# A change to a kernel

A Trainium2 kernel in Tile for eight cores. Each change is traced through the code before it is run; then its result is given, and at the end why.

## The inputs

From the reference program:

~~~python
D_MODEL = 2048
BATCH = 1
SEQ = 512
DEPTH = 1
CHUNK = 64
Q_BLOCK = 128
HEAD_DIM = 64
N_HEADS_DIFF = D_MODEL // (4 * HEAD_DIM)
N_HEADS_SB = D_MODEL // (4 * HEAD_DIM)
N_HEADS_CH = D_MODEL // (4 * HEAD_DIM)
DIFF_WIDTH = N_HEADS_DIFF * 2 * HEAD_DIM
SB_WIDTH = N_HEADS_SB * HEAD_DIM
CH_WIDTH = N_HEADS_CH * HEAD_DIM
MIX_WIDTH = DIFF_WIDTH + SB_WIDTH + CH_WIDTH
QKV_WIDTH = 3 * MIX_WIDTH
LEFT_CHUNKS = 8
BAND = (LEFT_CHUNKS + 1) * CHUNK
MAX_REL = 128
N_REL = (CHUNK - 1) + MAX_REL + 1
D_FF = 5632
CONV_WIDTH = 3
NORM_EPS = 1e-6
SUBLN_EPS = 1e-5
kernel_name = 'hybrid_chunk_causal_diff_sb_band_encoder'
_drawn_inputs = setup_float32
def setup_float32(seed: int = 0) -> dict:
    key = jax.random.key(0)
    ks = jax.random.split(key, 20)
    def nrm(k, shape, scale):
        return jax.random.normal(k, shape, jnp.float32) * scale
    def gain(k, shape):
        return 1.0 + nrm(k, shape, 0.05)
    return {
        'x': nrm(ks[0], (BATCH, SEQ, D_MODEL), 1.0),
        'attn_norm': gain(ks[1], (DEPTH, D_MODEL)),
        'w_qkv': nrm(ks[2], (DEPTH, D_MODEL, QKV_WIDTH), D_MODEL ** -0.5),
        'lambda_q1': nrm(ks[3], (DEPTH, HEAD_DIM), 0.1),
        'lambda_k1': nrm(ks[4], (DEPTH, HEAD_DIM), 0.1),
        'lambda_q2': nrm(ks[5], (DEPTH, HEAD_DIM), 0.1),
        'lambda_k2': nrm(ks[6], (DEPTH, HEAD_DIM), 0.1),
        'diff_subln': gain(ks[7], (DEPTH, 2 * HEAD_DIM)),
        'sb_norm': gain(ks[8], (DEPTH, N_HEADS_SB, HEAD_DIM)),
        'rel_bias': nrm(ks[9], (DEPTH, N_HEADS_CH, N_REL), 0.2),
        'ch_norm': gain(ks[10], (DEPTH, N_HEADS_CH, HEAD_DIM)),
        'w_o': nrm(ks[11], (DEPTH, MIX_WIDTH, D_MODEL), MIX_WIDTH ** -0.5),
        'ffn_norm': gain(ks[12], (DEPTH, D_MODEL)),
        'w_gate': nrm(ks[13], (DEPTH, D_MODEL, D_FF), D_MODEL ** -0.5),
        'w_up': nrm(ks[14], (DEPTH, D_MODEL, D_FF), D_MODEL ** -0.5),
        'conv_w': nrm(ks[15], (DEPTH, CONV_WIDTH, D_FF), CONV_WIDTH ** -0.5),
        'conv_b': nrm(ks[16], (DEPTH, D_FF), 0.02),
        'w_down': nrm(ks[17], (DEPTH, D_FF, D_MODEL), D_FF ** -0.5),
        'final_norm': gain(ks[18], (D_MODEL,)),
    }
def setup_float32(seed=0):
    import zlib
    import numpy as np
    out = dict(_drawn_inputs(seed))
    spreads = {}
    factors = {'lambda_q1': 4.379,
     'lambda_k1': 3.175,
     'lambda_q2': 64.0,
     'sb_norm': 2.939,
     'ch_norm': 2.73,
     'conv_b': 6.856,
     'diff_subln': 4.242,
     'ffn_norm': 3.115}
    for name, (base, spread) in spreads.items():
        noise = np.random.default_rng([zlib.crc32(name.encode()), seed]).standard_normal(out[name].shape)
        drawn = base * np.exp(spread * noise) if base else spread * noise
        out[name] = jnp.asarray(drawn.astype(out[name].dtype))
    for name, factor in factors.items():
        out[name] = (out[name] * factor).astype(out[name].dtype)
    return out
def setup_inputs():
    return {k: jnp.asarray(v).astype(jnp.bfloat16) for k, v in setup_float32(0).items()}
~~~

## The kernel

This version passes the check below. Parts that the changes do not touch are left out, as marked.

~~~python
import numpy as np
import concourse.bass as bass
from concourse import mybir
BF = mybir.dt.bfloat16
F32 = mybir.dt.float32
ACT = mybir.ActivationFunctionType
ALU = mybir.AluOpType
AX = mybir.AxisListType
GROUPS = [list(range(8))]
CORES = ("core_a", "core_b", "hbm")
NEG = -30000.0
def input_shard_spec():
    return {
        "w_o": (None, None, CORES),
        "w_gate": (None, None, CORES),
        "w_up": (None, None, CORES),
        "w_down": (None, None, CORES),
        "conv_w": (None, None, CORES),
        "conv_b": (None, CORES),
        "sb_norm": (None, CORES, None),
        "ch_norm": (None, CORES, None),
        "rel_bias": (None, CORES, None),
# ... lines 23 to 25 left out
def _alibi_table():
    p = np.arange(128)[:, None]
    j = np.arange(512)[None, :]
    dist = np.abs(p - j + 384).astype(np.float32)
    tab = np.stack([-(2.0 ** (-(h + 1))) * dist for h in range(8)]).astype(np.float32)
    mask = (j - 384) // 64 > p // 64
    tab = np.where(mask[None], np.float32(NEG), tab)
    return tab.reshape(8 * 128, 512)
class Timeline:
    def __init__(self):
        self.busy = []
    def reserve(self, at, dur):
        pos = 0
        for n, (b, e) in enumerate(self.busy):
            if at + dur <= b:
                pos = n
                break
            at = max(at, e)
        else:
            pos = len(self.busy)
        self.busy.insert(pos, (at, at + dur))
        return at + dur
def interleave(chains, banks, hop=0.2):
    now, free, events = 0.0, banks, {}
    engines = {e: Timeline() for e in "VAP"}
    live = [[g, 0.0, next(g)] for g in chains]
    while live:
        moved = True
        while moved:
            moved = False
            for c in list(live):
                while c[2] is not None and c[2][0] != "burst":
                    kind, arg = c[2][0], c[2][1]
                    if kind == "wait":
                        if arg not in events:
                            break
                        c[1] = max(c[1], events[arg])
                    elif kind == "take":
                        spare = c[2][3] if len(c[2]) > 2 and c[2][2] not in events else 0
                        if free < arg + spare or c[1] > now:
                            break
                        free -= arg
                        c[1] = now
                    elif kind == "give":
                        free += arg
                    elif kind == "set":
                        events[arg] = c[1] + (c[2][2] if len(c[2]) > 2 else 0.0)
                    elif kind == "ops":
                        last = None
                        for e, d in arg:
                            c[1] = engines[e].reserve(c[1] + (hop if e != last else 0.0), d)
                            last = e
                        c[1] += hop
                    c[2] = next(c[0], None)
                    moved = True
                if c[2] is None:
                    live.remove(c)
        if not live:
            break
        ready = [c for c in live if c[2][0] == "burst"]
        c = next((c for c in ready if c[1] <= now), None)
        if c is None:
            later = [c[1] for c in live if c[2][0] == "burst" or c[2][0] == "take" and c[1] > now]
            assert later, [c[2] for c in live]
            now = min(later)
            continue
        now = max(now, c[1]) + c[2][1]
        c[1] = now
        c[2] = next(c[0], None)
        if c[2] is None:
            live.remove(c)
def kernel(tc, ins, outs):
    nc = tc.nc
    PE, DVE, SC, PL, SP = nc.tensor, nc.vector, nc.scalar, nc.gpsimd, nc.sync
    pid = SP.partition_id()
    pid_g = PL.partition_id()
    out = outs[0][0]
    x = ins["x"][0]
    alibi_dram = nc.inline_tensor(_alibi_table(), name="alibi_table")
    relrow_dram = nc.dram_tensor("relrow_scratch", [1, 640], BF)
    SC.preload_act_table_set("natural_log_exp_and_others")
    P = tc.sbuf_pool(name="persist", bufs=1)
    pp = P.__enter__()
    psA_cm = tc.psum_pool(name="ps", bufs=1)
    ps = psA_cm.__enter__()
    def bank(shape, dt=F32, name="pb"):
        return ps.tile(shape, dt, tag="bank", bufs=8, name=name)
    wo = pp.tile([128, 16, 256], BF, name="wo")
    wgu = pp.tile([128, 16, 1408], BF, name="wgu")
    wd = pp.tile([128, 8, 5, 256], BF, name="wd")
    wd6 = pp.tile([128, 4, 256], BF, name="wd6")
    ygd = [pp.tile([128, 8, 256], BF, name=f"ygd{h}") for h in range(2)]
    ygs = [pp.tile([128, 8, 256], BF, name=f"ygs{h}") for h in range(2)]
    xg = [[pp.tile([128, 8, 256 + 4 * m], BF, name=f"xg{h}_{m}") for m in range(2)] for h in range(2)]
    x1T = pp.tile([128, 2, 512], BF, name="x1T")
    xsend = [[pp.tile([128, 256 + 4 * m], BF, name=f"xsend{h}_{m}") for m in range(2)] for h in range(2)]
    ph1_cm = tc.sbuf_pool(name="ph1", bufs=1)
    p1 = ph1_cm.__enter__()
    w1 = p1.tile([128, 16, 2, 3, 64], BF, name="w1")
    w2 = p1.tile([128, 16, 3, 128], BF, name="w2")
    wd_flat = wd[:].rearrange("p r t d -> p (r t d)")
    x0 = p1.tile([128, 2, 2048], BF, name="x0")
    xs = [x0[:], wd_flat[:, 0:4096].rearrange("p (b d) -> p b d", b=2)]
    hT = [p1.tile([128, 16, 256], BF, name=f"hT{h}") for h in range(2)]
    xcol = p1.tile([128, 4, 256], BF, name="xcol")
    ones_b = pp.tile([128, 128], BF, name="ones_b")
    DVE.memset(ones_b[:], 1.0)
    ones_f = pp.tile([128, 128], F32, name="ones_f")
    DVE.memset(ones_f[:], 1.0)
    ident_f = pp.tile([128, 128], F32, name="ident_f")
    PL.affine_select(out=ident_f[:], in_=ones_f[:], pattern=[[-1, 128]], compare_op=ALU.is_equal, fill=0.0, base=0, channel_multiplier=1)
    ident = pp.tile([128, 128], BF, name="ident")
    DVE.tensor_copy(ident[:], ident_f[:])
    anti = pp.tile([128, 128], BF, name="anti")
    PL.affine_select(out=anti[:], in_=ones_f[:], pattern=[[1, 128]], compare_op=ALU.is_equal, fill=0.0, base=-127, channel_multiplier=1)
    anti96 = pp.tile([96, 96], BF, name="anti96")
    PL.affine_select(out=anti96[:], in_=ones_f[0:96, 0:96], pattern=[[1, 96]], compare_op=ALU.is_equal, fill=0.0, base=-95, channel_multiplier=1)
    nones = pp.tile([128, 128], BF, name="nones")
    DVE.memset(nones[:], -1.0)
    negU = pp.tile([128, 128], BF, name="negU")
    PL.affine_select(out=negU[:], in_=nones[:], pattern=[[-1, 128]], compare_op=ALU.is_ge, fill=0.0, base=0, channel_multiplier=1)
    ones_d = pp.tile([128, 128], BF, name="ones_d")
    DVE.memset(ones_d[:], 1.0 / 128)
    ones_s = pp.tile([128, 128], BF, name="ones_s")
# ... lines 150 to 152 left out
    onec = pp.tile([128, 1], BF, name="onec")
    DVE.memset(onec[:], 1.0)
    nhalf = pp.tile([128, 2], F32, name="nhalf")
    DVE.memset(nhalf[:], -0.5)
    eps6 = pp.tile([128, 1], F32, name="eps6")
    DVE.memset(eps6[:], 1e-6)
    eps5 = pp.tile([128, 1], F32, name="eps5")
    DVE.memset(eps5[:], 1e-5)
    def load_x(h, c):
        SP.dma_start(
            out=xs[h][:, :, c * 512:(c + 1) * 512],
            in_=x[h * 256:(h + 1) * 256, c * 512:(c + 1) * 512].rearrange("(b p) d -> p b d", p=128),
        )
    wq = ins["w_qkv"][0]
    wq1 = wq[:, 3072:6144].rearrange("(k p) (s c) -> p k s c", p=128, c=512)
    wq2 = wq[:, 0:3072].rearrange("(k p) (s c) -> p k s c", p=128, c=1024)
    def load_w1(c):
        for k in range(4 * c, 4 * c + 4):
            SP.dma_start(out=w1[:, k].rearrange("p t s c -> p (t s) c"), in_=wq1[:, k, :, bass.ds(pid * 64, 64)])
    def load_w2(c):
        for k in range(4 * c, 4 * c + 4):
            SP.dma_start(out=w2[:, k], in_=wq2[:, k, :, bass.ds(pid * 128, 128)])
    grow = pp.tile([16, 128], BF, name="grow")
    SC.dma_start(out=grow[:], in_=ins["attn_norm"][0].rearrange("(k p) -> k p", p=128))
    relb = pp.tile([2, 96], BF, name="relb")
    SC.dma_start(out=relb[:], in_=ins["rel_bias"][0, 0].rearrange("(a p) -> a p", p=96))
    for c in range(4):
        load_x(0, c)
        load_x(1, c)
    for c in range(4):
        load_w1(c)
    for c in range(4):
        load_w2(c)
    alibi = pp.tile([128, 512], BF, name="alibi")
    PL.dma_start(out=alibi[:], in_=alibi_dram[bass.ds(pid_g * 128, 128), :])
    prow = pp.tile([31, 128], BF, name="prow")
    DVE.memset(prow[:], 0.0)
    PL.dma_start(out=prow[2:3, :], in_=ins["diff_subln"][0:1, :])
    PL.dma_start(out=prow[3:4, 0:64], in_=ins["sb_norm"][0, 0:1, :])
    PL.dma_start(out=prow[3:4, 64:128], in_=ins["ch_norm"][0, 0:1, :])
    lamv = pp.tile([128, 4, 64], BF, name="lamv")
    for i, n in enumerate(("lambda_q1", "lambda_k1", "lambda_q2", "lambda_k2")):
        PL.dma_start(out=lamv[:, i, :], in_=ins[n][0:1, :].broadcast_to([128, 64]))
    PL.dma_start(out=prow[4:6, :], in_=ins["ffn_norm"][0].rearrange("(a p) -> a p", p=128))
    for j in range(4):
        cv = ins["conv_w"][0, j, :] if j < 3 else ins["conv_b"][0, :]
        PL.dma_start(out=prow[6 + 5 * j:11 + 5 * j, :], in_=cv[0:640].rearrange("(t p) -> t p", p=128))
    PL.dma_start(out=prow[26:29, 0:64], in_=ins["conv_w"][0, :, 640:704])
    PL.dma_start(out=prow[29:30, 0:64], in_=ins["conv_b"][0:1, 640:704])
    gfin = pp.tile([128, 256], BF, name="gfin")
    PL.dma_start(out=gfin[:], in_=ins["final_norm"].rearrange("(o d) -> o d", o=1).broadcast_to([128, 256]))
    gcol_p = bank([128, 16], BF, name="gcol_p")
    PE.transpose(gcol_p[:], grow[:], ident[0:16, 0:16])
    gcol_f = pp.tile([128, 16], F32, name="gcol_f")
    DVE.tensor_copy(gcol_f[:], gcol_p[:])
    def cw(j, t, m):
        c = 6 + 5 * j + t if t < 5 else 26 + j
        return prm[0:m, c:c + 1]
    prm = pp.tile([128, 32], F32, name="prm")
    neglam = pp.tile([128, 1], F32, name="neglam")
    gy_f = pp.tile([128, 2], F32, name="gy_f")
    gffn_f = prm[:, 4:6]
    def lambda_column():
        lam2 = pp.tile([128, 2, 64], F32, name="lam2")
        DVE.tensor_tensor(lam2[:], lamv[:, 0:4:2, :], lamv[:, 1:4:2, :], ALU.mult)
        lams = pp.tile([128, 2], F32, name="lams")
        DVE.tensor_reduce(lams[:], lam2[:], AX.X, ALU.add)
        lame = pp.tile([128, 2], F32, name="lame")
        SC.activation(lame[:], lams[:], ACT.Exp)
        DVE.tensor_tensor(neglam[:], lame[:, 1:2], lame[:, 0:1], ALU.subtract)
        DVE.tensor_scalar(neglam[:], neglam[:], -0.2, None, ALU.add)
    def parameters(after, after2):
        prm_p = bank([128, 32], BF, name="prm_p")
        tp_ = PE.transpose(prm_p[:, 0:31], prow[:], ident[0:31, 0:31])
        tc.add_manual_dep(tp_.ins, after.ins.name, mybir.DependencyInfo(mybir.DependencyClass.NoSync, mybir.DependencyReason.DATA), reason="order")
        DVE.tensor_copy(prm[:, 0:31], prm_p[:, 0:31])
        DVE.tensor_scalar(gy_f[:, 0:1], prm[:, 2:3], 0.8, None, ALU.mult)
        DVE.tensor_copy(gy_f[:, 1:2], prm[:, 3:4])
    qbc = p1.tile([128, 2, 512], BF, name="qbc")
    qa = p1.tile([128, 2, 512], BF, name="qa")
# ... lines 233 to 235 left out
    kbc = p1.tile([128, 512], BF, name="kbc")
    ka = p1.tile([128, 512], BF, name="ka")
    vbc = p1.tile([128, 4, 2, 64], BF, name="vbc")
    va = p1.tile([128, 4, 128], BF, name="va")
    rb2 = [pp.tile([128, 256], F32, name=f"rb{h}") for h in range(2)]
    rst = [p1.tile([128, 2], F32, name=f"rst{h}") for h in range(2)]
    def broadcast_rows(pool, r, dst):
        rh = pool.tile([128, 2], BF, name="rh", tag="rh", bufs=2)
        DVE.tensor_copy(rh[:], r[:])
        parts = pool.tile([128, 2, 2], F32, name="rpt", tag="rpt", bufs=2)
        DVE.tensor_copy(parts[:, 0, :], rh[:])
        DVE.tensor_tensor(parts[:, 1, :], r[:], rh[:], ALU.subtract)
        dg = pool.tile([128, 2, 2, 128], BF, name="dgr", tag="dgr", bufs=1)
        for l in range(2):
            for b in range(2):
                DVE.tensor_scalar(dg[:, l, b, :], ident[:], parts[:, l, b:b + 1], None, ALU.mult)
        def finish():
            rp = bank([128, 256], name="rp")
            for l in range(2):
                PE.matmul(rp[:], ones_b[:], dg[:, l].rearrange("p b c -> p (b c)"), start=l == 0, stop=l == 1)
            DVE.tensor_copy(dst[:], rp[:])
        return finish
    def rms_x(h):
        ssq = p1.tile([128, 2], F32, name=f"ssq{h}")
        for b in range(2):
            SC.activation(wd_flat[:, 4096 + b * 2048:6144 + b * 2048], xs[h][:, b, :], ACT.Square, accum_out=ssq[:, b:b + 1])
        lg = p1.tile([128, 2], F32, name=f"lg{h}")
        SC.activation(lg[:], ssq[:], ACT.Ln, scale=1.0 / 2048, bias=eps6[:])
        SC.activation(rst[h][:], lg[:], ACT.Exp, scale=-0.5)
    def transpose_chunk(h, c):
        tp = bank([128, 4, 256], BF, name="tp")
        for j in range(4):
            for b in range(2):
                PE.transpose(tp[:, j, b * 128:(b + 1) * 128], xs[h][:, b, (4 * c + j) * 128:(4 * c + j + 1) * 128], ident[:])
        if h and c:
            for j in range(4):
                SC.activation(hT[h][:, 4 * c + j, :], tp[:, j, :], ACT.Copy, scale=gcol_f[:, 4 * c + j:4 * c + j + 1])
        else:
            DVE.tensor_tensor(hT[h][:, 4 * c:4 * c + 4, :], tp[:], gcol_f[:, 4 * c:4 * c + 4].unsqueeze(2).broadcast_to([128, 4, 256]), ALU.mult)
    def qk_steps(h, g, ks, qk):
        for k in ks:
            if g == 1:
                lq, lk = (w1[:, k, t, 0:2].rearrange("p s c -> p (s c)") for t in range(2))
            else:
                lq, lk = w2[:, k, 0, :], w2[:, k, 1, :]
            st, sp = k == 0, k == 15
            PE.matmul(qk[:, 0, :], lq, hT[h][:, k, :], start=st, stop=sp, skip_group_check=True)
            last = PE.matmul(qk[:, 1, :], lk, hT[h][:, k, :], start=False, stop=sp, skip_group_check=True)
        return last
    def v_steps(h, g, ks, vv):
        for k in ks:
            rv = w1[:, k, :, 2, :] if g == 1 else w2[:, k, 2, :]
            for b in range(2):
                PE.matmul(vv[:, 2 * h + b, :], hT[h][:, k, b * 128:(b + 1) * 128], rv, start=k == 0 and b == 0 and h == 0, stop=k == 15, skip_group_check=True)
    def qkv_evac(h, g, qk, vv):
        q, kk, v = (qbc, kbc, vbc) if g == 1 else (qa, ka, va)
        cs = slice(h * 256, h * 256 + 256)
        lo, hi = slice(0, 64), slice(64, 128)
        DVE.scalar_tensor_tensor(q[lo, 0, cs], qk[lo, 0, :], 0.125, rb2[h][lo], ALU.mult, ALU.mult)
        if g == 1:
            DVE.tensor_tensor(kk[lo, cs], qk[hi, 0, :], rb2[h][hi], ALU.mult)
            DVE.scalar_tensor_tensor(q[hi, 1, cs], qk[lo, 1, :], 0.125, rb2[h][lo], ALU.mult, ALU.mult)
            d = DVE.tensor_tensor(kk[hi, cs], qk[hi, 1, :], rb2[h][hi], ALU.mult)
        else:
            DVE.scalar_tensor_tensor(q[hi, 1, cs], qk[hi, 0, :], 0.125, rb2[h][hi], ALU.mult, ALU.mult)
            d = DVE.tensor_tensor(kk[:, cs], qk[:, 1, :], rb2[h][:], ALU.mult)
        for b in range(2):
            o = v[:, 2 * h + b]
            if g == 1:
                o = o.rearrange("p s c -> p (s c)")
            SC.activation(o, vv[:, 2 * h + b, :], ACT.Copy, scale=rst[h][:, b:b + 1])
        return d
    def qkv_tiles():
        return bank([128, 2, 256], name="qk")
    def v_tile():
        return bank([128, 4, 128], name="vv")
    def band_table():
        relc = pp.tile([96, 2], BF, name="relc")
        relc_p = bank([96, 2], BF, name="relc_p")
        PE.transpose(relc_p[:], relb[:], ident[0:2, 0:2])
        DVE.tensor_copy(relc[:], relc_p[:])
        return lambda: band_finish(relc)
    def band_finish(relc):
        relp = bank([1, 192], name="relp")
        PE.matmul(relp[:, 0:96], relc[:, 1:2], anti96[:], start=True, stop=True)
        PE.matmul(relp[:, 96:192], relc[:, 0:1], anti96[:], start=False, stop=True, skip_group_check=True)
        relrow = pp.tile([1, 640], BF, name="relrow")
        DVE.memset(relrow[:], 1.0)
        DVE.tensor_copy(relrow[:, 383:575], relp[:])
        DVE.tensor_scalar(relrow[:, 0:383], relrow[:, 0:383], relrow[:, 383:384], None, ALU.mult)
        DVE.tensor_scalar(relrow[:, 575:640], relrow[:, 575:640], relrow[:, 574:575], None, ALU.mult)
        PL.dma_start(out=relrow_dram[:, :], in_=relrow[:])
        band = pp.tile([128, 512], BF, name="band")
        src = relrow_dram[0:1, 0:512]
        PL.dma_start(out=band[:], in_=bass.AP(src.tensor, src.offset, [[1, 128], [1, 512]]))
        PL.memset(band[64:128, 448:512], NEG)
        return band
    def pv(oT, rows, cols, lhs, rhs, first):
        PE.matmul(oT[rows, 0, cols], lhs, rhs, start=first, stop=True, skip_group_check=True)
    def stick_breaking(h, oT):
# ... lines 336 to 339 left out
        def diag_off(kb):
            return where[kb][1] + (128 if kb == 2 * h + 1 and where[kb][2] == 256 else 0)
        def mask(t, kb):
            d = t[:, diag_off(kb):diag_off(kb) + 128]
            PL.affine_select(out=d, in_=d, pattern=[[1, 128]], compare_op=ALU.is_gt, fill=0.0, base=0, channel_multiplier=-1)
        def scores():
            for ti, bl in enumerate(tiles):
                W = sum(w for _, w in bl)
# ... lines 348 to 354 left out
            for ti, bl in enumerate(tiles):
                W = sum(w for _, w in bl)
                e = p1.tile([128, 512], F32, name="sbe", tag="sbe", bufs=3)
# ... lines 358 to 365 left out
        def suffix():
# ... lines 367 to 372 left out
            for ti, bl in enumerate(tiles):
                W = sum(w for _, w in bl)
# ... lines 375 to 379 left out
        def values():
            for n, (kb, w) in enumerate(blocks):
                ti, off, _ = where[kb]
                pv(oT, slice(0, 64), slice(256 - w, 256), vbc[:, kb, 0, :], aas[ti][:, off:off + w], n == 0)
        return scores, suffix, values
    def softmax_block(i, maps, table, flipm, kk, name):
        W = (i + 1) * 128
        nm = len(maps)
        negm = p1.tile([128, 2], F32, name=name + "m", tag=name + "m", bufs=2)
        ls = p1.tile([128, 2], F32, name=name + "l", tag=name + "l", bufs=2)
        e = p1.tile([128, nm, 512], BF, name=name + "e", tag=name + "e", bufs=2)
# ... lines 391 to 397 left out
        dg = p1.tile([128, 2, 128], BF, name=name + "d", tag=name + "d", bufs=2)
        pts = p1.tile([128, 512], BF, name=name + "p", tag=name + "p", bufs=2)
        def scores():
# ... lines 401 to 411 left out
            rl = p1.tile([128, 2], F32, name=name + "r", tag=name + "r", bufs=2)
# ... lines 413 to 417 left out
        def normalise():
            first = True
            for kb in range(i + 1):
                for m in range(nm):
                    PE.matmul(pt[:, kb * 128:(kb + 1) * 128], e[:, m, kb * 128:(kb + 1) * 128], dg[:, m, :], start=first, stop=True, skip_group_check=True)
                    first = False
            if nm == 2:
                DVE.tensor_copy(pts[:, :W], pt)
            else:
                SC.activation(pts[:, :W], pt, ACT.Copy)
        return scores, normalise, pts
    def attention_block(i, oT, started, diff):
        if diff:
            scores, normalise, pts = softmax_block(i, [qa[:, 0, :], qa[:, 1, :]], alibi, ident, ka, "a")
        else:
            scores, normalise, pts = softmax_block(i, [qbc[:, 1, :]], band, anti, kbc, "c")
        def values():
            cols = slice((i % 2) * 128, (i % 2) * 128 + 128)
            for kb in range(i + 1):
                w = pts[:, kb * 128:(kb + 1) * 128]
                if diff:
                    pv(oT, slice(0, 128), cols, va[:, kb, :], w, not started)
                else:
                    pv(oT, slice(64, 128), cols, vbc[:, kb, 1, :], w, not started)
                started.append(1)
        return scores, normalise, values
    def head_norm(oT, ones, eps, g, ysend):
        sq = p1.tile([128, 256], BF, name="sq", tag="sq", bufs=2)
        SC.activation(sq[:], oT[:, 0, :], ACT.Square)
        def finish():
            ss = oT[:, 1, :]
            PE.matmul(ss, ones[:], sq[:], start=False, stop=True, skip_group_check=True)
            r = p1.tile([128, 256], F32, name="rr", tag="rr", bufs=1)
            SC.activation(r[:], ss, ACT.Ln, bias=eps[:])
            SC.activation(r[:], r[:], ACT.Exp, scale=-0.5)
            DVE.scalar_tensor_tensor(ysend[:], oT[:, 0, :], g, r[:], ALU.mult, ALU.mult)
        return finish
    korder = list(range(0, 16, 2)) + list(range(1, 16, 2))
    vshared = {}
    def ffn_steps(h, t, gu, ns):
        first = None
        for n in ns:
            k = korder[n]
            xk = xg[h][k % 2][:, k // 2, 0:256]
            if t < 5:
                for i in range(2):
                    d = PE.matmul(gu[:, i, :], wgu[:, k, i * 768 + t * 128:i * 768 + (t + 1) * 128], xk, start=n == 0 and i == 0, stop=n == 15, skip_group_check=True)
            else:
                d = PE.matmul(gu[:, 0, :], wgu[:, k, 640:768], xk, start=n == 0, stop=n == 15)
            first = first or d
        return first
    def ffn_matmul(h, t):
        gu = bank([128, 2, 256], name="gu")
        first = ffn_steps(h, t, gu, range(16))
        tc.add_manual_dep(first.ins, vshared["last"].ins.name, mybir.DependencyInfo(mybir.DependencyClass.NoSync, mybir.DependencyReason.DATA), reason="order")
        return gu
    def rms_x1(h, pool):
        st = pool.tile([128, 2], F32, name="st", tag="st", bufs=2)
        DVE.tensor_reduce(st[:], xg[h][1][:, :, 256:260].rearrange("p r (l b) -> p b r l", b=2), AX.XY, ALU.add)
        DVE.tensor_scalar(st[:], st[:], 1.0 / 2048, 1e-6, ALU.mult, ALU.add)
        PL.tensor_tensor(st[:], st[:], nhalf[:], ALU.pow)
        return broadcast_rows(pool, st, rb2[h])
    ys_d = [p1.tile([128, 256], BF, name=f"ysd{h}") for h in range(2)]
    ys_s = [p1.tile([128, 256], BF, name=f"yss{h}") for h in range(2)]
    with tc.collective(replica_groups=GROUPS, shared_outs=[t[:] for t in ygd + ygs + xg[0] + xg[1]], sems=8) as cc:
        def send(dst, src, sem):
            inc = cc.remote_dma_broadcast_einops(dst[:], src[:], remote_sem=sem, repeat="R p f -> S p R f")
            cc.wait_inc(sem, inc, acquire=[dst[:]])
        class OutProj:
            def __init__(self, h):
                self.h = h
                self.sq = p1.tile([128, 2, 256], BF, name="sqx", tag="sqx", bufs=1)
                self.xo = [bank([128, 2, 256], name="xo") for _ in range(2)]
            def residual(self, m):
                for b in range(2):
                    PE.matmul(self.xo[m][:, 0, b * 128:(b + 1) * 128], xcol[:, 2 * self.h + b, m * 128:(m + 1) * 128], ident[:], start=b == 0, stop=False, skip_group_check=True)
            def heads(self, m, diff, rs):
                src, base = (ygd, 0) if diff else (ygs, 8)
                for r in rs:
                    PE.matmul(self.xo[m][:, 0, :], wo[:, base + r, m * 128:(m + 1) * 128], src[self.h][:, r, :], start=False, stop=diff and r == 7, skip_group_check=True)
            def done(self, m):
                h, xo = self.h, self.xo[m][:, 0, :]
                DVE.tensor_scalar(xsend[h][m][:, 0:256], xo, gffn_f[:, m:m + 1], None, ALU.mult)
                if m == 0:
                    send(xg[h][0], xsend[h][0], cc.sems[4 + 2 * h])
                SC.activation(self.sq[:, m, :], xo, ACT.Square)
                SC.activation(x1T[:, m, h * 256:h * 256 + 256], xo, ACT.Copy)
            def sumsq(self):
                h = self.h
                s1 = self.xo[0][:, 1, 0:2]
                for m in range(2):
                    for b in range(2):
                        self.last = PE.matmul(s1[:, b:b + 1], self.sq[:, m, b * 128:(b + 1) * 128], onec[:], start=False, stop=m == 1, skip_group_check=True)
                DVE.tensor_copy(xsend[h][1][:, 256:258], s1)
                DVE.tensor_tensor(xsend[h][1][:, 258:260], s1, xsend[h][1][:, 256:258], ALU.subtract)
                send(xg[h][1], xsend[h][1], cc.sems[5 + 2 * h])
        qk1, qk3, vv1 = qkv_tiles(), qkv_tiles(), v_tile()
        with tc.manual_schedule(engines={mybir.EngineType.PE, mybir.EngineType.DVE, mybir.EngineType.Activation}):
            transpose_chunk(0, 0)
            transpose_chunk(1, 0)
            for c in range(1, 4):
                transpose_chunk(0, c)
                transpose_chunk(1, c)
            band_rows = band_table()
            rms_x(0)
            rows = broadcast_rows(p1, rst[0], rb2[0])
            rms_x(1)
            for h, c in ((0, 0), (1, 0), (0, 1), (1, 1), (0, 2), (0, 3)):
                if (h, c) == (0, 1):
                    band = band_rows()
                if (h, c) == (0, 3):
                    rows()
                ks = range(4 * c, 4 * c + 4)
                last = qk_steps(h, 1, ks, (qk1, qk3)[h])
                v_steps(h, 1, ks, vv1)
            qkv_evac(0, 1, qk1, vv1)
        paced = []
        def pace(d, n=5):
            if len(paced) >= n:
                tc.add_manual_dep(d.ins, paced[-n].ins.name, mybir.DependencyInfo(mybir.DependencyClass.Sync, mybir.DependencyReason.DATA), reason="pace")
            paced.append(d)
        SP.dma_start(out=xcol[:], in_=x[:, bass.ds(pid * 256, 256)].rearrange("(b p) d -> p b d", p=128))
        wo_d = ins["w_o"][0]
        SP.dma_start(out=wo[:, 0:8, :], in_=wo_d[0:1024, :].rearrange("(r p) d -> p r d", p=128))
        SP.dma_start(out=wo[0:64, 8:16, :], in_=wo_d[1024:1536, :].rearrange("(r p) d -> p r d", p=64))
        SP.dma_start(out=wo[64:128, 8:16, :], in_=wo_d[1536:2048, :].rearrange("(r p) d -> p r d", p=64))
        for c in range(8):
            rows, ks = slice(c * 256, (c + 1) * 256), slice(2 * c, 2 * c + 2)
            pace(SP.dma_start(out=wgu[:, ks, 0:704], in_=ins["w_gate"][0, rows, :].rearrange("(k p) f -> p k f", p=128)))
            pace(SP.dma_start(out=wgu[:, ks, 768:1408], in_=ins["w_up"][0, rows, 0:640].rearrange("(k p) f -> p k f", p=128)))
            pace(SP.dma_start(out=wgu[:, ks, 704:768], in_=ins["w_up"][0, rows, 640:704].rearrange("(k p) f -> p k f", p=128)))
        wdd = ins["w_down"][0].rearrange("(r f) d -> r f d", r=8)
        for r in range(8):
            pace(SP.dma_start(out=wd[:, r], in_=wdd[r, 0:640, :].rearrange("(t p) d -> p t d", p=128)), 2)
        for o in range(2):
            pace(SP.dma_start(out=wd6[o * 64:o * 64 + 64], in_=wdd[o:8:2, 640:704, :].rearrange("r p d -> p r d")), 2)
        oTs, oTd, gus = {}, {}, {}
        starts = {("s", 0): [], ("s", 1): [], ("d", 0): [], ("d", 1): []}
        def sb_chain(h):
            nz = h + 1
            yield "wait", f"q{h}"
            if h:
                yield "wait", "sb0"
            yield "take", nz + 1, "oTd0", 2 * h
            oTs[h] = bank([128, 2, 256], name="oTs")
            scores, suffix, values = stick_breaking(h, oTs[h])
            yield "set", f"oTs{h}"
            yield "burst", 0.2 * nz
            scores()
            for d in (0.0, 0.12)[:nz][::-1]:
                yield "ops", [("V", 0.47 + d), ("A", 0.82 + 2 * d), ("V", 0.47 + d)]
            yield "ops", [("P", 0.5)]
            yield "burst", 0.4 * nz
            suffix()
            yield "ops", [("A", 0.4 * nz), ("P", 0.5)]
            yield "burst", 0.3 * nz
            values()
            yield "give", nz
            yield "set", f"sb{h}"
        def softmax_chain(i, diff):
            h = i // 2
            nb = 2 if diff and i >= 2 else 1
            yield "wait", f"qa{h}" if diff else f"oTs{h}"
            if not diff and i >= 2:
                yield "wait", f"c{i - 2}"
            if diff and i % 2:
                yield "wait", f"oTd{h}"
            yield "take", nb + (diff and i % 2 == 0), "oTd0", 0 if h == 0 else 2
            if diff and i % 2 == 0:
                oTd[h] = bank([128, 2, 256], name="oTd")
                yield "set", f"oTd{h}"
            oT = oTd[h] if diff else oTs[h]
            scores, normalise, values = attention_block(i, oT, starts["d" if diff else "s", h], diff)
            yield "burst", (0.14 * (i + 1)) * (1 + diff)
            scores()
            red, ex = 0.07 + 0.13 * (i + 1), 0.23 + 0.105 * (i + 1)
            if diff:
                yield "ops", [("V", 2 * red), ("A", 2 * ex), ("V", 0.5)]
            else:
                yield "ops", [("V", red), ("A", ex), ("V", 0.25)]
            yield "burst", 0.066 * (i + 1) * (1 + diff)
            normalise()
            yield "ops", [("V" if diff else "A", red)]
            yield "burst", 0.066 * (i + 1)
            values()
            yield "give", nb
            yield "set", f"{'d' if diff else 'c'}{i}"
        def norm_chain(h, diff):
            for e in ([f"d{2 * h}", f"d{2 * h + 1}"] if diff else [f"sb{h}", f"c{2 * h}", f"c{2 * h + 1}"]):
                yield "wait", e
            if diff:
                f = head_norm(oTd[h], ones_d, eps5, gy_f[:, 0:1], ys_d[h])
            else:
                f = head_norm(oTs[h], ones_s, eps6, gy_f[:, 1:2], ys_s[h])
            yield "ops", [("A", 0.26)]
            yield "burst", 0.14
            f()
            yield "ops", [("A", 0.7), ("V", 0.4)]
            if diff:
                send(ygd[h], ys_d[h], cc.sems[2 * h + 1])
            else:
                send(ygs[h], ys_s[h], cc.sems[2 * h])
            yield "set", f"yg{'d' if diff else 's'}{h}", 3.4
            yield "give", 1
        def qkv_chain(h):
            if h == 0:
                vshared[0] = v_tile()
            else:
                yield "wait", "qkv0"
                yield "take", 1
            qk, vv = qkv_tiles(), vshared[0]
            for k in range(16):
                yield "burst", 0.4
                qk_steps(h, 2, [k], qk)
                v_steps(h, 2, [k], vv)
            qkv_evac(h, 2, qk, vv)
            if h == 0:
                lambda_column()
            yield "set", f"qkv{h}"
            yield "ops", [("A", 0.5), ("V", 1.1)]
            yield "set", f"qa{h}"
            yield "give", 1 + h
        def out_chain(h):
            if h:
                yield "wait", "x1T0"
            yield "wait", f"ygs{h}"
            yield "take", 2
            o = OutProj(h)
            for m in range(2):
                yield "burst", 0.14
                o.residual(m)
                for j in range(2):
                    yield "burst", 0.53
                    o.heads(m, False, range(4 * j, 4 * j + 4))
            yield "wait", f"ygd{h}"
            for m in range(2):
                for j in range(2):
                    yield "burst", 0.53
                    o.heads(m, True, range(4 * j, 4 * j + 4))
                o.done(m)
                if m == 0:
                    yield "set", f"x{h}_0", 4.0
            yield "set", f"x1T{h}"
            yield "ops", [("A", 0.52)]
            yield "burst", 0.06
            o.sumsq()
            vshared["last"] = o.last
            yield "ops", [("V", 0.6)]
            yield "set", f"x{h}_1", 3.4
            yield "give", 2
        def ffn_chain(t):
            yield "wait", "x0_0"
            yield "take", 1
            gus[t] = bank([128, 2, 256], name="gu")
            for n in range(16):
                if n == 8:
                    yield "wait", "x0_1"
                yield "burst", 0.27
                ffn_steps(0, t, gus[t], [n])
        def rms_chain():
            yield "wait", "x0_1"
            yield "take", 1
            f = rms_x1(0, p1)
            yield "ops", [("V", 0.2), ("P", 0.66), ("V", 0.9)]
            yield "burst", 0.27
            f()
            yield "give", 1
        def first_chain():
            yield "ops", [("V", 1.4)]
            yield "set", "q0"
            rows = broadcast_rows(p1, rst[1], rb2[1])
            yield "ops", [("V", 0.9)]
            yield "burst", 0.27
            rows()
            for k in range(8, 16):
                yield "burst", 0.4
                d = qk_steps(1, 1, [k], qk3)
                v_steps(1, 1, [k], vv1)
            parameters(d, qkv_evac(1, 1, qk3, vv1))
            yield "ops", [("V", 1.4)]
            yield "set", "q1"
            yield "give", 2
        chains = [rms_chain(), norm_chain(0, False), norm_chain(0, True),
                  sb_chain(0), softmax_chain(0, False), softmax_chain(1, False),
                  softmax_chain(0, True), softmax_chain(1, True),
                  norm_chain(1, False), norm_chain(1, True), sb_chain(1), softmax_chain(2, False), softmax_chain(3, False),
                  first_chain(), qkv_chain(0), out_chain(0), softmax_chain(2, True), softmax_chain(3, True), qkv_chain(1),
                  out_chain(1), ffn_chain(0), ffn_chain(1), ffn_chain(2), ffn_chain(3)]
        with tc.manual_schedule(engines={mybir.EngineType.PE}):
            interleave(chains, 4)
    ph1_cm.__exit__(None, None, None)
    ph2_cm = tc.sbuf_pool(name="ph2", bufs=1, reuse_waits="tile")
    p2 = ph2_cm.__enter__()
    actg = [[p2.tile([128, 8, 256], BF, name=f"ag{h}_{t}") for t in range(6)] for h in range(2)]
    og = [p2.tile([128, 8, 258], BF, name=f"og{i}") for i in range(4)]
    with tc.collective(replica_groups=GROUPS, shared_outs=[t[:] for a in actg for t in a[:5]] + [a[5][0:64] for a in actg] + [t[:] for t in og], sems=16) as cc:
        def send2(dst, src, sem):
            inc = cc.remote_dma_broadcast_einops(dst[:], src[:], remote_sem=sem, repeat="R p f -> S p R f")
            cc.wait_inc(sem, inc, acquire=[dst[:]])
        halo = [p2.tile([128, 2], BF, name=f"halo{t}") for t in range(6)]
        def ffn_act(h, t, gu):
            m = 128 if t < 5 else 64
            g = p2.tile([128, 2, 258], BF, name="gs", tag="gs", bufs=3)
# ... lines 721 to 731 left out
            c = p2.tile([128, 256], BF, name="cs", tag="cs", bufs=3)
# ... lines 733 to 735 left out
            s = p2.tile([128, 256], BF, name="ss", tag="ss", bufs=3)
            SC.activation(s[0:m], c[0:m], ACT.Silu, bias=cw(3, t, m))
            a = p2.tile([128, 256], BF, name="as", tag="as", bufs=6)
# ... lines 739 to 742 left out
        def down_tile(i):
# ... lines 744 to 755 left out
            os_ = p2.tile([128, 258], BF, name="os", tag="os", bufs=2)
            jk = p2.tile([128, 256], BF, name="jk", tag="jk", bufs=2)
            sf = p2.tile([128, 1], F32, name="sf", tag="sf", bufs=2)
# ... lines 759 to 763 left out
        def final_tile(i):
            st = p2.tile([128, 1], F32, name="fst", tag="fst", bufs=2)
# ... lines 766 to 768 left out
            o = p2.tile([128, 8, 256], BF, name="fo", tag="fo", bufs=2)
# ... lines 770 to 795 left out
~~~

## The check

Each version is built for the chip and then run in the instruction-level simulator with its race detector on. The run must end, and the outputs must be finite and agree with the reference within bounds. A version can fail by a data race, a semaphore race, a deadlock, NaN or inf, wrong values, a read of memory that it has not written, or a refusal by the build. The simulator fills memory that was never written with NaN and refuses most reads of bytes that still belong to an earlier tile. Tile gives a tile its slot at its first write; tiles of one tag take their slots in the order in which the code first writes them, while other ready work may be reordered; a deadlock over slots is found when the kernel is built.

## Change 1, to the kernel above

~~~diff
--- before.py
+++ after.py
@@ -45,10 +45,10 @@
             pos = len(self.busy)
         self.busy.insert(pos, (at, at + dur))
         return at + dur
-def interleave(chains, banks, hop=0.2):
-    now, free, events = 0.0, banks, {}
+def interleave(chains, banks, start, hop=0.2):
+    now, free, events = start, banks, {}
     engines = {e: Timeline() for e in "VAP"}
-    live = [[g, 0.0, next(g)] for g in chains]
+    live = [[g, start, next(g)] for g in chains]
     while live:
         moved = True
         while moved:
@@ -70,6 +70,8 @@
                         free += arg
                     elif kind == "set":
                         events[arg] = c[1] + (c[2][2] if len(c[2]) > 2 else 0.0)
+                    elif kind == "at":
+                        c[1] = max(c[1], arg)
                     elif kind == "ops":
                         last = None
                         for e, d in arg:
@@ -97,8 +99,6 @@
 def kernel(tc, ins, outs):
     nc = tc.nc
     PE, DVE, SC, PL, SP = nc.tensor, nc.vector, nc.scalar, nc.gpsimd, nc.sync
-    pid = SP.partition_id()
-    pid_g = PL.partition_id()
     out = outs[0][0]
     x = ins["x"][0]
     alibi_dram = nc.inline_tensor(_alibi_table(), name="alibi_table")
@@ -158,6 +158,8 @@
     DVE.memset(eps6[:], 1e-6)
     eps5 = pp.tile([128, 1], F32, name="eps5")
     DVE.memset(eps5[:], 1e-5)
+    relrow = pp.tile([1, 640], BF, name="relrow")
+    DVE.memset(relrow[:], 1.0)
     def load_x(h, c):
         SP.dma_start(
             out=xs[h][:, :, c * 512:(c + 1) * 512],
@@ -173,16 +175,21 @@
         for k in range(4 * c, 4 * c + 4):
             SP.dma_start(out=w2[:, k], in_=wq2[:, k, :, bass.ds(pid * 128, 128)])
     grow = pp.tile([16, 128], BF, name="grow")
-    SC.dma_start(out=grow[:], in_=ins["attn_norm"][0].rearrange("(k p) -> k p", p=128))
     relb = pp.tile([2, 96], BF, name="relb")
-    SC.dma_start(out=relb[:], in_=ins["rel_bias"][0, 0].rearrange("(a p) -> a p", p=96))
     for c in range(4):
         load_x(0, c)
-        load_x(1, c)
+    SC.dma_start(out=grow[:], in_=ins["attn_norm"][0].rearrange("(k p) -> k p", p=128))
+    SC.dma_start(out=relb[:], in_=ins["rel_bias"][0, 0].rearrange("(a p) -> a p", p=96))
+    load_x(1, 0)
+    pid = SP.partition_id()
     for c in range(4):
         load_w1(c)
+    load_x(1, 1)
     for c in range(4):
         load_w2(c)
+    load_x(1, 2)
+    load_x(1, 3)
+    pid_g = PL.partition_id()
     alibi = pp.tile([128, 512], BF, name="alibi")
     PL.dma_start(out=alibi[:], in_=alibi_dram[bass.ds(pid_g * 128, 128), :])
     prow = pp.tile([31, 128], BF, name="prow")
@@ -201,10 +208,11 @@
     PL.dma_start(out=prow[29:30, 0:64], in_=ins["conv_b"][0:1, 640:704])
     gfin = pp.tile([128, 256], BF, name="gfin")
     PL.dma_start(out=gfin[:], in_=ins["final_norm"].rearrange("(o d) -> o d", o=1).broadcast_to([128, 256]))
-    gcol_p = bank([128, 16], BF, name="gcol_p")
-    PE.transpose(gcol_p[:], grow[:], ident[0:16, 0:16])
     gcol_f = pp.tile([128, 16], F32, name="gcol_f")
-    DVE.tensor_copy(gcol_f[:], gcol_p[:])
+    def gains():
+        gcol_p = bank([128, 16], BF, name="gcol_p")
+        PE.transpose(gcol_p[:], grow[:], ident[0:16, 0:16])
+        DVE.tensor_copy(gcol_f[:], gcol_p[:])
     def cw(j, t, m):
         c = 6 + 5 * j + t if t < 5 else 26 + j
         return prm[0:m, c:c + 1]
@@ -221,10 +229,9 @@
         SC.activation(lame[:], lams[:], ACT.Exp)
         DVE.tensor_tensor(neglam[:], lame[:, 1:2], lame[:, 0:1], ALU.subtract)
         DVE.tensor_scalar(neglam[:], neglam[:], -0.2, None, ALU.add)
-    def parameters(after, after2):
+    def parameters():
         prm_p = bank([128, 32], BF, name="prm_p")
-        tp_ = PE.transpose(prm_p[:, 0:31], prow[:], ident[0:31, 0:31])
-        tc.add_manual_dep(tp_.ins, after.ins.name, mybir.DependencyInfo(mybir.DependencyClass.NoSync, mybir.DependencyReason.DATA), reason="order")
+        PE.transpose(prm_p[:, 0:31], prow[:], ident[0:31, 0:31])
         DVE.tensor_copy(prm[:, 0:31], prm_p[:, 0:31])
         DVE.tensor_scalar(gy_f[:, 0:1], prm[:, 2:3], 0.8, None, ALU.mult)
         DVE.tensor_copy(gy_f[:, 1:2], prm[:, 3:4])
@@ -255,19 +262,27 @@
                 PE.matmul(rp[:], ones_b[:], dg[:, l].rearrange("p b c -> p (b c)"), start=l == 0, stop=l == 1)
             DVE.tensor_copy(dst[:], rp[:])
         return finish
-    def rms_x(h):
-        ssq = p1.tile([128, 2], F32, name=f"ssq{h}")
+    ssq = [p1.tile([128, 2, 4], F32, name=f"ssq{h}") for h in range(2)]
+    def square_x(h, cs, c):
         for b in range(2):
-            SC.activation(wd_flat[:, 4096 + b * 2048:6144 + b * 2048], xs[h][:, b, :], ACT.Square, accum_out=ssq[:, b:b + 1])
+            SC.activation(wd_flat[:, 4096:4096 + 2048][:, cs], xs[h][:, b, cs], ACT.Square, accum_out=ssq[h][:, b, c:c + 1])
+    def rms_x(h, n):
         lg = p1.tile([128, 2], F32, name=f"lg{h}")
-        SC.activation(lg[:], ssq[:], ACT.Ln, scale=1.0 / 2048, bias=eps6[:])
+        if n > 1:
+            DVE.tensor_reduce(lg[:], ssq[h][:, :, 0:n], AX.X, ALU.add)
+            src = lg
+        else:
+            src = ssq[h][:, :, 0]
+        SC.activation(lg[:], src if n == 1 else lg[:], ACT.Ln, scale=1.0 / 2048, bias=eps6[:])
         SC.activation(rst[h][:], lg[:], ACT.Exp, scale=-0.5)
     def transpose_chunk(h, c):
         tp = bank([128, 4, 256], BF, name="tp")
         for j in range(4):
             for b in range(2):
                 PE.transpose(tp[:, j, b * 128:(b + 1) * 128], xs[h][:, b, (4 * c + j) * 128:(4 * c + j + 1) * 128], ident[:])
-        if h and c:
+        return tp
+    def evac_chunk(h, c, tp):
+        if h and c == 2:
             for j in range(4):
                 SC.activation(hT[h][:, 4 * c + j, :], tp[:, j, :], ACT.Copy, scale=gcol_f[:, 4 * c + j:4 * c + j + 1])
         else:
@@ -319,8 +334,6 @@
         relp = bank([1, 192], name="relp")
         PE.matmul(relp[:, 0:96], relc[:, 1:2], anti96[:], start=True, stop=True)
         PE.matmul(relp[:, 96:192], relc[:, 0:1], anti96[:], start=False, stop=True, skip_group_check=True)
-        relrow = pp.tile([1, 640], BF, name="relrow")
-        DVE.memset(relrow[:], 1.0)
         DVE.tensor_copy(relrow[:, 383:575], relp[:])
         DVE.tensor_scalar(relrow[:, 0:383], relrow[:, 0:383], relrow[:, 383:384], None, ALU.mult)
         DVE.tensor_scalar(relrow[:, 575:640], relrow[:, 575:640], relrow[:, 574:575], None, ALU.mult)
@@ -513,23 +526,30 @@
                 send(xg[h][1], xsend[h][1], cc.sems[5 + 2 * h])
         qk1, qk3, vv1 = qkv_tiles(), qkv_tiles(), v_tile()
         with tc.manual_schedule(engines={mybir.EngineType.PE, mybir.EngineType.DVE, mybir.EngineType.Activation}):
-            transpose_chunk(0, 0)
-            transpose_chunk(1, 0)
-            for c in range(1, 4):
-                transpose_chunk(0, c)
-                transpose_chunk(1, c)
+            def qkv1(h, c):
+                ks = range(4 * c, 4 * c + 4)
+                qk_steps(h, 1, ks, (qk1, qk3)[h])
+                v_steps(h, 1, ks, vv1)
+            tps = [transpose_chunk(0, 0)]
+            gains()
+            evac_chunk(0, 0, tps[0])
+            tp = transpose_chunk(0, 1)
             band_rows = band_table()
-            rms_x(0)
+            evac_chunk(0, 1, tp)
+            tps = [transpose_chunk(0, c) for c in (2, 3)]
+            evac_chunk(0, 2, tps[0])
+            band = band_rows()
+            evac_chunk(0, 3, tps[1])
+            square_x(0, slice(0, 2048), 0)
+            rms_x(0, 1)
+            qkv1(0, 0)
+            evac_chunk(1, 0, transpose_chunk(1, 0))
+            qkv1(1, 0)
             rows = broadcast_rows(p1, rst[0], rb2[0])
-            rms_x(1)
-            for h, c in ((0, 0), (1, 0), (0, 1), (1, 1), (0, 2), (0, 3)):
-                if (h, c) == (0, 1):
-                    band = band_rows()
-                if (h, c) == (0, 3):
-                    rows()
-                ks = range(4 * c, 4 * c + 4)
-                last = qk_steps(h, 1, ks, (qk1, qk3)[h])
-                v_steps(h, 1, ks, vv1)
+            qkv1(0, 1)
+            rows()
+            for c in (2, 3):
+                qkv1(0, c)
             qkv_evac(0, 1, qk1, vv1)
         paced = []
         def pace(d, n=5):
@@ -541,16 +561,13 @@
         SP.dma_start(out=wo[:, 0:8, :], in_=wo_d[0:1024, :].rearrange("(r p) d -> p r d", p=128))
         SP.dma_start(out=wo[0:64, 8:16, :], in_=wo_d[1024:1536, :].rearrange("(r p) d -> p r d", p=64))
         SP.dma_start(out=wo[64:128, 8:16, :], in_=wo_d[1536:2048, :].rearrange("(r p) d -> p r d", p=64))
-        for c in range(8):
-            rows, ks = slice(c * 256, (c + 1) * 256), slice(2 * c, 2 * c + 2)
-            pace(SP.dma_start(out=wgu[:, ks, 0:704], in_=ins["w_gate"][0, rows, :].rearrange("(k p) f -> p k f", p=128)))
-            pace(SP.dma_start(out=wgu[:, ks, 768:1408], in_=ins["w_up"][0, rows, 0:640].rearrange("(k p) f -> p k f", p=128)))
-            pace(SP.dma_start(out=wgu[:, ks, 704:768], in_=ins["w_up"][0, rows, 640:704].rearrange("(k p) f -> p k f", p=128)))
-        wdd = ins["w_down"][0].rearrange("(r f) d -> r f d", r=8)
-        for r in range(8):
-            pace(SP.dma_start(out=wd[:, r], in_=wdd[r, 0:640, :].rearrange("(t p) d -> p t d", p=128)), 2)
-        for o in range(2):
-            pace(SP.dma_start(out=wd6[o * 64:o * 64 + 64], in_=wdd[o:8:2, 640:704, :].rearrange("r p d -> p r d")), 2)
+        for lo, hi in ((0, 384), (384, 704)):
+            for c in range(8):
+                rows, ks = slice(c * 256, (c + 1) * 256), slice(2 * c, 2 * c + 2)
+                for name, off, e in (("w_gate", 0, hi), ("w_up", 768, min(hi, 640))):
+                    pace(SP.dma_start(out=wgu[:, ks, off + lo:off + e], in_=ins[name][0, rows, lo:e].rearrange("(k p) f -> p k f", p=128)))
+                if lo:
+                    pace(SP.dma_start(out=wgu[:, ks, 704:768], in_=ins["w_up"][0, rows, 640:704].rearrange("(k p) f -> p k f", p=128)))
         oTs, oTd, gus = {}, {}, {}
         starts = {("s", 0): [], ("s", 1): [], ("d", 0): [], ("d", 1): []}
         def sb_chain(h):
@@ -603,7 +620,7 @@
             yield "give", nb
             yield "set", f"{'d' if diff else 'c'}{i}"
         def norm_chain(h, diff):
-            for e in ([f"d{2 * h}", f"d{2 * h + 1}"] if diff else [f"sb{h}", f"c{2 * h}", f"c{2 * h + 1}"]):
+            for e in (["prm", f"d{2 * h}", f"d{2 * h + 1}"] if diff else ["prm", f"sb{h}", f"c{2 * h}", f"c{2 * h + 1}"]):
                 yield "wait", e
             if diff:
                 f = head_norm(oTd[h], ones_d, eps5, gy_f[:, 0:1], ys_d[h])
@@ -627,6 +644,7 @@
                 yield "take", 1
             qk, vv = qkv_tiles(), vshared[0]
             for k in range(16):
+                yield "at", 18.9 + 0.55 * k
                 yield "burst", 0.4
                 qk_steps(h, 2, [k], qk)
                 v_steps(h, 2, [k], vv)
@@ -668,6 +686,7 @@
         def ffn_chain(t):
             yield "wait", "x0_0"
             yield "take", 1
+            yield "at", 46.0 if t < 3 else 57.0
             gus[t] = bank([128, 2, 256], name="gu")
             for n in range(16):
                 if n == 8:
@@ -683,28 +702,58 @@
             f()
             yield "give", 1
         def first_chain():
+            arrive = (0.0, 17.0, 28.0, 29.0)
+            for c in range(4):
+                if c:
+                    yield "at", arrive[c]
+                    yield "take", 1
+                    yield "burst", 0.95
+                    evac_chunk(1, c, transpose_chunk(1, c))
+                    square_x(1, slice(c * 512, (c + 1) * 512), c)
+                    if c == 3:
+                        rms_x(1, 4)
+                        rows = broadcast_rows(p1, rst[1], rb2[1])
+                    yield "ops", [("A", 1.44)] if c == 2 else [("V", 1.14)]
+                    yield "give", 1
+                    for k in range(4 * c, 4 * c + 4):
+                        yield "burst", 0.4
+                        qk_steps(1, 1, [k], qk3)
+                        v_steps(1, 1, [k], vv1)
+                else:
+                    square_x(1, slice(0, 512), 0)
+            yield "ops", [("V", 0.6)]
+            yield "take", 1
+            yield "burst", 0.27
+            rows()
+            yield "give", 1
+            qkv_evac(1, 1, qk3, vv1)
+            yield "ops", [("V", 1.8)]
+            yield "set", "q1"
+            yield "give", 2
+        def start_chain():
             yield "ops", [("V", 1.4)]
             yield "set", "q0"
-            rows = broadcast_rows(p1, rst[1], rb2[1])
-            yield "ops", [("V", 0.9)]
-            yield "burst", 0.27
-            rows()
-            for k in range(8, 16):
-                yield "burst", 0.4
-                d = qk_steps(1, 1, [k], qk3)
-                v_steps(1, 1, [k], vv1)
-            parameters(d, qkv_evac(1, 1, qk3, vv1))
-            yield "ops", [("V", 1.4)]
-            yield "set", "q1"
-            yield "give", 2
+            yield "at", 17.5
+            yield "take", 1
+            yield "burst", 0.13
+            parameters()
+            yield "ops", [("V", 0.3)]
+            yield "give", 1
+            yield "set", "prm"
         chains = [rms_chain(), norm_chain(0, False), norm_chain(0, True),
                   sb_chain(0), softmax_chain(0, False), softmax_chain(1, False),
                   softmax_chain(0, True), softmax_chain(1, True),
+                  start_chain(), qkv_chain(0),
                   norm_chain(1, False), norm_chain(1, True), sb_chain(1), softmax_chain(2, False), softmax_chain(3, False),
-                  first_chain(), qkv_chain(0), out_chain(0), softmax_chain(2, True), softmax_chain(3, True), qkv_chain(1),
+                  first_chain(), out_chain(0), softmax_chain(2, True), softmax_chain(3, True), qkv_chain(1),
                   out_chain(1), ffn_chain(0), ffn_chain(1), ffn_chain(2), ffn_chain(3)]
         with tc.manual_schedule(engines={mybir.EngineType.PE}):
-            interleave(chains, 4)
+            interleave(chains, 4, 16.0)
+        wdd = ins["w_down"][0].rearrange("(r f) d -> r f d", r=8)
+        for r in range(8):
+            pace(SP.dma_start(out=wd[:, r], in_=wdd[r, 0:640, :].rearrange("(t p) d -> p t d", p=128)), 2)
+        for o in range(2):
+            pace(SP.dma_start(out=wd6[o * 64:o * 64 + 64], in_=wdd[o:8:2, 640:704, :].rearrange("r p d -> p r d")), 2)
     ph1_cm.__exit__(None, None, None)
     ph2_cm = tc.sbuf_pool(name="ph2", bufs=1, reuse_waits="tile")
     p2 = ph2_cm.__enter__()
~~~

### Trace

1. Hunks in order:
 - `interleave` gains `start` and an "at" event.
 - `pid` and `pid_g` move down.
 - `relrow` and its memset move to setup.
 - The x, w1 and w2 loads are reordered, and the two SC loads move.
 - `gcol_p` goes into `gains()`.
 - `parameters()` loses its manual dependency.
 - `ssq` becomes two [128,2,4] tiles, written by `square_x` and read by `rms_x(h, n)`.
 - `transpose_chunk` returns `tp`, and `evac_chunk` copies it.
 - The manual-schedule prologue is rewritten.
 - The wgu loads are split at column 384, and the wd/wd6 loads move after `interleave`.
 - `norm_chain` waits for "prm"; `qkv_chain` and `ffn_chain` gain "at".
 - `first_chain` is split, with `start_chain` new.

2. Names. `load_w1` and `load_w2` read `pid` at call time, and `pid = SP.partition_id()` stands before the first `load_w1(c)`. The `xcol` load comes later still. `pid_g` is set just before the alibi DMA. `band_finish` now finds `relrow` in the enclosing scope, memset at setup. The kernel's `rows` is called as `rows()` before the wgu loop rebinds it to a slice, and `first_chain` has its own local `rows`. All resolve.

3. Sums of squares. For h=0, `square_x(0, slice(0, 2048), 0)` writes `ssq[0][:, b, 0]` for both b, and `rms_x(0, 1)` reads `ssq[h][:, :, 0]`, shape [128,2]. For h=1, c=0 comes from the `else` branch of `first_chain`, and c=1, 2, 3 from the bursts. `rms_x(1, 4)` follows c=3 and reduces [128,2,4] over X to [128,2] in F32. Every read column is written, and the four 512-column parts cover 2048. The scratch `wd_flat[:, 4096:6144]` misses xs[1] at 0:4096.

4. Does a wd load overwrite xs[1] while it is still wanted? xs[1] is `wd_flat[:, 0:4096]`, and its transposes and squares for c=1..3 are now emitted inside `interleave`. Had wd stayed ahead of that call, those reads would get weights. The diff places `for r in range(8): pace(SP.dma_start(out=wd[:, r]...` after `interleave(chains, 4, 16.0)`, so the reads come earlier in the trace and Tile orders the writes behind them. Closed by that move.

5. wgu coverage. Pass (0,384) fills gate 0:384 and up 768:1152. Pass (384,704) fills gate 384:704 and up 1152:1408, and `if lo` fills 704:768. All 1408 columns are written once per k pair.

6. Prologue slots, 8 banks. First writes in order: tp00, gcol_p, tp01, relc_p, tp02, tp03, relp, qk1 make eight; vv1 is ninth and needs one of the earlier tiles' release. DVE order is gcol copy, evac00, relc copy, evac01, evac02, relrow work, evac03. Each depends only on PE work issued before it, so tp00 is released without any later PE instruction. tp10, qk3 and rp follow with plenty released. No cycle.

7. Accumulation. vv1 is cleared only at h=0, k=0, b=0; `qkv1(0, 0)` precedes `qkv1(1, 0)`, whose columns have clear bits and overwrite, as the Trainium skill's PSUM page describes for groups sharing a bank. Later h=1 steps k=4..15 add. Each half of qk3 is likewise begun by k=0.

8. Does `qkv_chain(1)` emit k=8 or k=12 before `evac_chunk(1, 2)` or `(1, 3)` has written hT[1]? It has no event on `first_chain`, so the clock decides. From 16.0 with four banks: `first_chain` takes one at 17, bursts to 17.95 and emits evac(1,1). sb0 takes 2, and softmax 0 and 1 one each, so `start_chain` waits until about 23.3. `qkv_chain(0)` starts at 18.9; once late it runs nearly without gaps, ending near 27.6. `first_chain`, ahead in the list, does k=6 and k=7 to 28.4, takes a bank, and emits evac(1,2) at about 29.4, before `qkv_chain(1)` has run one step.

9. Continuing: `qkv_chain(1)` runs about k=0..2 while `first_chain` waits on its 1.44 of A. sm(0,True) and sm(1,True) take three banks at about 30.2, leaving one. `first_chain` does k=8..11, takes that bank near 33.1, and emits evac(1,3) near 34.1; `qkv_chain(1)` is at about k=3. Both chunks are written well before k=8 and k=12.

10. Is `rb2[1]` read by `qkv_evac(1, 2, ...)` before `rows()`? `out_chain(0)` may take two banks near 34.2, but softmax 1 returns one near 36. `first_chain` does k=12..15 and finds that bank near 38. `qkv_chain(1)` still owes some 13 steps, 5.2 units, behind both chains in the list, so its evacuation comes later. `rst[1]` was emitted with evac(1,3). Margin holds.

11. Tag `dgr`, bufs=1: a deadlock would need `rms_x1`'s diagonal to be created between `broadcast_rows(p1, rst[1], ...)` and its `rows()`. `rms_chain` waits for "x0_1", which needs ygd0 (about 41) plus the projection and 3.4. That is past 38.

12. Bank budget later. qk3, vv1, qk and the second v tile are the four held, 8 − 4 = 4. `first_chain` now takes and gives its tp and rp banks, then gives 2; `start_chain` takes and gives 1. After "q1", sb1 takes 3 and sm2F 1; `out_chain(0)` returns 2 and `qkv_chain(1)` 2, toward sm(2,True)'s 3. Could ffn (4) and `out_chain(1)` (2) starve it? `out_chain(1)` needs ygs1, some units later.

13. Parameters. prm and gy_f readers: `head_norm` now follows "prm"; `gffn_f` is read after ygs, hence after "prm"; `cw` in phase 2. `start_chain` emits `parameters()` near 23.5, before norm(0,False) near 25. The bodies of `scores`, `suffix` and `softmax_block` are partly left out; nothing printed shows them touching moved tiles beyond `band`, set in the prologue.

14. Weighing. No printed line gives a read ahead of its write, a slot cycle, or a lost wait. The riskiest access is hT[1] in `qkv_chain(1)`, ordered only by modelled time; `first_chain`'s earlier place in `chains`, with "at" 28.0 and 29.0, puts evac first. The xs[1] alias is closed by the moved wd loads. The forecast is a pass, with residual doubt about the hand-run clock.

Verdict before the run: it passes the check (chance of passing: 80 in 100).

### Result

The version passed the check.

## Why change 1 passed

A near version read memory that it had not written, or went out of bounds:

~~~text
concourse.bass_interp.WorkerFailure: Worker process crashed during simulation: 1 (exit code 1), 2 (exit code 1), 3 (exit code 1), 4 (exit code 1), 5 (exit code 1), 6 (exit code 1), 7 (exit code 1), 8 (exit code 1)
Worker 1 raised RuntimeError: Attempt to read data for sbuf tensor gy_f_231 (id: 53) accessed memory that's uninitialized
(The other workers' errors are in this exception's `raised`, and on stderr.)
~~~

From that version to this one (the hunks that bear on the fault; 3 others are left out):

~~~diff
--- before.py
+++ after.py
@@ -230,8 +230,7 @@
         DVE.tensor_tensor(neglam[:], lame[:, 1:2], lame[:, 0:1], ALU.subtract)
         DVE.tensor_scalar(neglam[:], neglam[:], -0.2, None, ALU.add)
-    def parameters(after, after2):
+    def parameters():
         prm_p = bank([128, 32], BF, name="prm_p")
-        tp_ = PE.transpose(prm_p[:, 0:31], prow[:], ident[0:31, 0:31])
-        tc.add_manual_dep(tp_.ins, after.ins.name, mybir.DependencyInfo(mybir.DependencyClass.NoSync, mybir.DependencyReason.DATA), reason="order")
+        PE.transpose(prm_p[:, 0:31], prow[:], ident[0:31, 0:31])
         DVE.tensor_copy(prm[:, 0:31], prm_p[:, 0:31])
         DVE.tensor_scalar(gy_f[:, 0:1], prm[:, 2:3], 0.8, None, ALU.mult)
@@ -627,5 +621,5 @@
             yield "set", f"{'d' if diff else 'c'}{i}"
         def norm_chain(h, diff):
-            for e in ([f"d{2 * h}", f"d{2 * h + 1}"] if diff else [f"sb{h}", f"c{2 * h}", f"c{2 * h + 1}"]):
+            for e in (["prm", f"d{2 * h}", f"d{2 * h + 1}"] if diff else ["prm", f"sb{h}", f"c{2 * h}", f"c{2 * h + 1}"]):
                 yield "wait", e
             if diff:
@@ -733,5 +727,5 @@
             rows()
             yield "give", 1
-            parameters(d, qkv_evac(1, 1, qk3, vv1))
+            qkv_evac(1, 1, qk3, vv1)
             yield "ops", [("V", 1.8)]
             yield "set", "q1"
@@ -740,4 +734,11 @@
             yield "ops", [("V", 1.4)]
             yield "set", "q0"
+            yield "at", 17.5
+            yield "take", 1
+            yield "burst", 0.13
+            parameters()
+            yield "ops", [("V", 0.3)]
+            yield "give", 1
+            yield "set", "prm"
         chains = [rms_chain(), norm_chain(0, False), norm_chain(0, True),
                   sb_chain(0), softmax_chain(0, False), softmax_chain(1, False),
~~~

The easiest place to break was `gy_f`. `head_norm` uses `gy_f[:, 0:1]` or `gy_f[:, 1:2]` as the operand `g`, and only `parameters()` writes it. Chain bodies are emitted in `interleave`'s modelled order, and Tile can make a read wait only for a write already traced.

In the near version `parameters(d, qkv_evac(1, 1, qk3, vv1))` stood at the end of `first_chain`, apart from the chain that sets `q0`. In the version that passed, that point lies behind `arrive = (0.0, 17.0, 28.0, 29.0)`, a line that no printed hunk touches. `norm_chain(0, False)` waited only for `sb0`, `c0` and `c1`, which depend on `q0`, so its `f()` was traced first. The message names `gy_f_231` as uninitialized; the reader is likely that `DVE.scalar_tensor_tensor`. The rule, a read needs an earlier write, comes from the message.

In the kernel before the change, `first_chain` had no "at" and ran early, which protected the same wait list by model time alone.

Here `parameters()` runs in `start_chain`, then `yield "set", "prm"`, and both `norm_chain` wait lists begin with "prm". The order no longer rests on the clock. `gffn_f`, a view of `prm`, follows through `ygs`.

The kernel before the change traced the wd loads before `interleave`; left there, they would now be traced over xs[1] while chunks 1 to 3 were still to be read. Moving them after the call closes that. The printed hunks do not show where the near version had them, and the effect of the move alone was not run.

On a chip. No chip run of this version is shown, and a pass in the simulator leaves that open.

The trace in hindsight. The forecast was right. Step 13 decided it: `head_norm` follows "prm", and `parameters()` is modelled near 23.5 against norm(0, False) near 25. The explicit wait holds whatever those figures are. Step 4 also names the other moved lines, wd behind the xs[1] reads, with the correct columns 0:4096.



Recounted: wgu's 1408 columns, the eight first banks with vv1 ninth, and takes of 3 for sb1 and sm(2, True) agree with the code. Steps 8 to 12 rest on a hand-run clock; their late times are approximate. The pass settles the doubts about hT[1], `rb2[1]`, `dgr` and bank starvation for this schedule. Step 13 set aside the left-out parts of `scores`, `suffix` and `softmax_block`.

To carry over. When a change delays a chain that also writes shared parameters, check every chain that reads them for an explicit wait on that write, since a modelled clock that ordered them before may no longer do so. Check likewise that loads into aliased memory are still traced after its last reader.
